# A change to a kernel

A Trainium2 kernel in Tile. Each change is traced through the code before it is run; then its result is given, and at the end why.

## The inputs

From the reference program:

~~~python
D_MODEL = 1024
BATCH = 1
SEQ = 128
DEPTH = 1
DEC_BATCH = 1
DEC_SEQ = 1024
PAST_LEN = 128
GRID_W = 64
GLA_HEADS = 4
GLA_DK = D_MODEL // 16
GLA_DV = D_MODEL // 8
GLA_LOWRANK = 16
GLA_GATE_NORM = 16.0
HGRN_HEADS = 4
HGRN_EXPAND = D_MODEL // 8
HGRN_DV = D_MODEL // 8
GLA_KW = GLA_HEADS * GLA_DK
GLA_VW = GLA_HEADS * GLA_DV
HGRN_KW = HGRN_HEADS * HGRN_EXPAND
HGRN_VW = HGRN_HEADS * HGRN_DV
IN_SIZES = (GLA_KW, GLA_KW, GLA_VW, GLA_VW, 2 * GLA_LOWRANK, HGRN_KW, 2 * HGRN_KW, HGRN_VW, HGRN_VW)
IN_WIDTH = GLA_KW * 2 + GLA_VW * 2 + 2 * GLA_LOWRANK + HGRN_KW * 3 + HGRN_VW * 2
FFN_HIDDEN = ((8 * D_MODEL // 3 + 127) // 128) * 128
CONV_W = 3
CHUNK = 16
EPS = 1e-6
kernel_name = 'hybrid_gla_hgrn2_diffusion_step'
_drawn_inputs = setup_inputs
def setup_inputs(seed: int = 0) -> dict:
    key = jax.random.key(seed)
    ks = jax.random.split(key, 24)
    n = lambda i, shape: jax.random.normal(ks[i], shape, jnp.float32)
    return {
        'x_prompt': n(0, (BATCH, SEQ, D_MODEL)),
        'x_sample': n(1, (DEC_BATCH, DEC_SEQ, D_MODEL)),
        'state_gla': 0.5 * n(2, (DEC_BATCH, DEPTH, 2, GLA_HEADS, GLA_DK, GLA_DV)),
        'state_hgrn': 0.5 * n(3, (DEC_BATCH, DEPTH, 2, HGRN_HEADS, HGRN_EXPAND, HGRN_DV)),
        'c': n(4, (DEC_BATCH, D_MODEL)),
        'c_ctx': n(5, (D_MODEL,)),
        'w_ada': 0.5 * D_MODEL ** -0.5 * n(6, (DEPTH, D_MODEL, 6 * D_MODEL)),
        'b_ada': 0.02 * n(7, (DEPTH, 6 * D_MODEL)),
        'norm1': 1.0 + 0.02 * n(8, (DEPTH, D_MODEL)),
        'norm2': 1.0 + 0.02 * n(9, (DEPTH, D_MODEL)),
        'w_in': D_MODEL ** -0.5 * n(10, (DEPTH, D_MODEL, IN_WIDTH)),
        'w_gla_up': GLA_LOWRANK ** -0.5 * n(11, (DEPTH, 2, GLA_LOWRANK, GLA_KW)),
        'b_gla': 0.1 * n(12, (DEPTH, 2, GLA_KW)),
        'hgrn_lb': 0.5 * n(13, (DEPTH + 1, 2, HGRN_KW)),
        'gla_norm': 1.0 + 0.02 * n(14, (DEPTH, GLA_DV)),
        'hgrn_norm': 1.0 + 0.02 * n(15, (DEPTH, HGRN_DV)),
        'w_out': D_MODEL ** -0.5 * n(16, (DEPTH, D_MODEL, D_MODEL)),
        'w_ffn_up': D_MODEL ** -0.5 * n(17, (DEPTH, D_MODEL, 2 * FFN_HIDDEN)),
        'ffn_conv': (CONV_W * CONV_W) ** -0.5 * n(18, (DEPTH, CONV_W, CONV_W, 2 * FFN_HIDDEN)),
        'b_ffn_conv': 0.02 * n(19, (DEPTH, 2 * FFN_HIDDEN)),
        'w_ffn_down': FFN_HIDDEN ** -0.5 * n(20, (DEPTH, FFN_HIDDEN, D_MODEL)),
        'final_norm': 1.0 + 0.02 * n(21, (D_MODEL,)),
    }
def setup_inputs(seed=0):
    import zlib
    import numpy as np
    out = dict(_drawn_inputs(seed))
    spreads = {}
    factors = {'state_gla': 8.0,
     'state_hgrn': 7.513,
     'norm2': 8.0,
     'gla_norm': 8.0,
     'hgrn_norm': 8.0,
     'b_ffn_conv': 8.0,
     'final_norm': 2.749}
    for name, (base, spread) in spreads.items():
        noise = np.random.default_rng([zlib.crc32(name.encode()), seed]).standard_normal(out[name].shape)
        drawn = base * np.exp(spread * noise) if base else spread * noise
        out[name] = __import__('jax').numpy.asarray(drawn.astype(out[name].dtype))
    for name, factor in factors.items():
        out[name] = (out[name] * factor).astype(out[name].dtype)
    return out
~~~

## The kernel

This version passes the check below. Parts that the changes do not touch are left out, as marked.

~~~python
from contextlib import ExitStack, nullcontext
from itertools import chain
import concourse.bass as bass
import concourse.tile as tile
from concourse import mybir
from concourse._compat import with_exitstack
F32 = mybir.dt.float32
F32R = mybir.dt.float32r
BF16 = mybir.dt.bfloat16
U8 = mybir.dt.uint8
AF = mybir.ActivationFunctionType
ALU = mybir.AluOpType
PSUM = bass.MemoryType.PSUM
DRAM = bass.MemoryType.DRAM
P = 128
D = 1024
# ... lines 17 to 19 left out
KT = 8
BL = 384
NHID = 22
NPAIR = 11
HID = 2816
GRID = 64
# ... lines 26 to 33 left out
def flat(t):
    n = len(t.shape)
    if n == 2:
        return t
    names = " ".join("abcdef"[: n - 1])
    return t.rearrange(f"p {names} -> p ({names})")
@with_exitstack
def kernel_body(ctx: ExitStack, tc: tile.TileContext, ins, outs, stop=None):
    nc = tc.nc
    y_prompt, y_sample, new_gla, new_hgrn = outs
    def pool(stack, name, bufs, space=None, side=None):
        kw = {} if space is None else {"space": space}
        if side is not None:
            kw["side"] = side
        return stack.enter_context(tc.tile_pool(name=name, bufs=bufs, reuse_waits="tile", **kw))
# ... lines 49 to 55 left out
    es_w = ExitStack()
# ... lines 57 to 59 left out
    dram = pool(ctx, "dram", 1, DRAM)
    masks = mixc.tile([P, 7, P], U8, name="masks")
    low_masks = mixc.tile([P, NLOW, LB], U8, name="low_masks")
    ident = const.tile([P, P], F32, name="ident")
    mhalf = const.tile([P, 1], F32, name="mhalf")
    nc.gpsimd.memset(mhalf, -0.5)
    one_c = const.tile([P, 1], F32, name="one_c")
    nc.gpsimd.memset(one_c, 1.0)
    scr_merged = [[dram.tile([P, 2, 2, BL], F32, name=f"scr_m{p}_{b}") for b in range(3)] for p in range(4)]
    scr_wo = [dram.tile([P, 2, D], F32, name=f"scr_wo{f}") for f in range(8)]
    scr_x1 = [dram.tile([P, D], F32, name=f"scr_x1_{t}") for t in range(NTILE)]
    scr_pre = [dram.tile([P, D], F32, name=f"scr_pre_{t}") for t in range(6)]
    scr_lr = [dram.tile([P, BL], F32, name=f"scr_lr{b}") for b in range(3)]
# ... lines 73 to 79 stand in the diff
    slots = {"w": [wpa], "raw": [rawp], "n": 0, "fixed": None, "raws": []}
    def turn(key):
        slots["n"] += 1
        return slots[key][slots["n"] // 2 % len(slots[key])]
    def next_raw():
        slots["raws"].append(slots["raws"].pop(0))
        return slots["raws"][-1]
    def load_w(srcs, shape, eng):
        if slots["fixed"]:
            raw = next_raw()
            hi, lo = slots["fixed"].pop(0)
            slots["fixed"].append((hi, lo))
# ... lines 92 to 105 left out
    def split_w_out(f):
        for i, t in enumerate(load_w(w_out[f * P : (f + 1) * P, :], [D], nc.gpsimd)):
            nc.gpsimd.dma_start(scr_wo[f][:, i, :], t.bitcast(F32))
    def reload_w_out(f):
        slots["n"] += 1
        wp = turn("w")
        hi = wp["h"].tile([P, D], F32R, name="wh", tag="wh")
        lo = wp["l"].tile([P, D], F32R, name="wl", tag="wl")
# ... lines 114 to 118 left out
    def w_rows(wap, r, eng):
        return load_w(wap[r * P : (r + 1) * P, :], [D], eng)
# ... lines 121 to 173 left out
    lo_t, hi_t, lo_f, hi_f = slice(0, 512), slice(512, NS), slice(0, 512), slice(512, D)
    def row(c, fs):
        return w_down[c * P : (c + 1) * P, fs]
    PRODUCTS = {
        1: lambda j: (scr_g[2 * j][:, lo_t], row(2 * j, lo_f)),
        2: lambda j: (scr_g[2 * j + 1][:, lo_t], row(2 * j + 1, lo_f)),
        3: lambda j: (scr_s[j][:, 3], row(2 * j + 1, hi_f)),
# ... lines 181 to 194 left out
    for f in range(NHID):
# ... lines 196 to 219 left out
    es_ps1 = ExitStack()
# ... lines 221 to 225 left out
    es_h = ExitStack()
    hp = pool(es_h, "h1", 48, side="right")
    es1 = ExitStack()
    pjp = pool(es1, "pj", 13)
    es0 = ExitStack()
# ... lines 231 to 239 left out
    def load_bias(gi, g):
# ... lines 241 to 243 left out
        for v in range(2):
            dst = bass.AP(t.tensor, t.offset + v * pitch, [[32 * pitch, 4], [1, 512]])
            nc.scalar.dma_start(dst, ins["b_ada"][0, gi * 2048 : (gi + 1) * 2048].rearrange("(j n) -> j n", j=4))
# ... lines 247 to 267 left out
    def ada_cols(g, js, dst):
# ... lines 269 to 271 left out
        for jj, j in enumerate(js):
            nc.vector.tensor_copy(dst[:, 4 * jj : 4 * jj + 4, :], pt[:, :, 32 * j : 32 * j + 2])
# ... lines 274 to 277 left out
    for nm, ap, n in (
        ("norm1", ins["norm1"].rearrange("o (k p) -> (o k) p", p=P), 8),
        ("norm2", ins["norm2"].rearrange("o (k p) -> (o k) p", p=P), 8),
        ("b_gla", ins["b_gla"].rearrange("o d (k p) -> (o d k) p", p=P), 4),
        ("lb", ins["hgrn_lb"].rearrange("l d (k p) -> (l d k) p", p=P), 16),
        ("gla_norm", ins["gla_norm"], 1),
# ... lines 284 to 291 left out
    def load_x(t):
        x_in[t] = (xp if t > 5 else wap_).tile([P, D], F32, name="xt", tag="xt" if t > 5 else "wa")
        nc.sync.dma_start(x_in[t], x_src(t))
    def rstd_of(sq_pool, x, tag, junk=None):
        if junk is None:
            junk = sq_pool.tile([P, D], BF16, name="junk", tag="junk" + tag, bufs=1)
        st = sq_pool.tile([P, 2], F32, name="st", tag="st" + tag, bufs=4)
        nc.scalar.activation(junk, x, AF.Square, accum_out=st[:, 0:1])
        nc.vector.tensor_scalar(st[:, 0:1], st[:, 0:1], 1.0 / D, EPS, op0=ALU.mult, op1=ALU.add)
# ... lines 301 to 306 left out
    for i in range(2):
# ... lines 308 to 310 left out
        for v in range(2):
            dst = bass.AP(t.tensor, t.offset + v * pitch, [[32 * pitch, 2], [1, 512]])
            nc.scalar.dma_start(
                dst, ins["b_ada"][0, 0:2048].rearrange("(j h n) -> h j n", j=2, h=2)[i]
# ... lines 315 to 319 left out
        for kt in range(KT):
# ... lines 321 to 349 left out
    s1 = [mixc.tile([P, 4, 2], F32, name=f"s1_{i}") for i in range(2)]
    b1 = [mixc.tile([P, 4, 2], F32, name=f"b1_{i}") for i in range(2)]
    def ada_first(i):
# ... lines 353 to 357 left out
        for v in range(2):
            nc.vector.scalar_tensor_tensor(
                s1[i][:, :, v],
# ... lines 361 to 380 left out
    def modulate(g, xns, s, b, hi, lo, psum, tpool, lo_eng, each=None, t_act=(), kts=range(KT)):
        for kt in kts:
            pool_, tag = psum[kt % len(psum)]
            pt = pool_.tile([P, BL], F32, name="x", tag=tag)
            for i in range(3):
                nc.tensor.transpose(pt[:, i * P : (i + 1) * P], xns[i][:, kt * P : (kt + 1) * P], ident)
            t = tpool.tile([P, BL], F32, name="tt", tag="tt")
            parts = [(0, BL, 1)] if g < 2 else [(0, 2 * P, 1), (2 * P, BL, 0)]
            for c0, c1, v in parts:
                if kt in t_act:
                    nc.scalar.activation(
                        t[:, c0:c1], pt[:, c0:c1], AF.Identity, scale=s(kt, v), bias=b(kt, v)
                    )
                    continue
                nc.vector.tensor_scalar(
                    t[:, c0:c1], pt[:, c0:c1], s(kt, v), b(kt, v), op0=ALU.mult, op1=ALU.add
                )
            h_, l_ = hi(kt, g), lo(kt, g)
            for (c0, c1, hp_), (_, _, lp_) in zip(h_, l_):
                nc.scalar.activation(hp_, t[:, c0:c1], AF.Copy)
                split_lo(lo_eng[kt % len(lo_eng)], lp_, t[:, c0:c1], hp_)
# ... lines 402 to 409 left out
        for kt in range(KT):
# ... lines 411 to 416 left out
    def evac(ps, nm, scale=1.0):
# ... lines 418 to 421 left out
    for g in (2, 1, 0):
# ... lines 423 to 425 left out
        xns = [x_in[t] for t in range(3 * g, 3 * g + 3)]
# ... lines 427 to 437 left out
        for i in range(2):
            if g == 2 and i == 1:
                ada_first(1)
            modulate(
                g,
                xns,
                lambda k, v: s1[k // 4][:, k % 4, v : v + 1],
# ... lines 445 to 473 left out
    es0.close()
    s2 = const.tile([P, KT, 2], F32, name="s2")
    b2 = const.tile([P, KT, 2], F32, name="b2")
    gate1, conv_c, last_head, w_late, again = {}, [], [], {}, {}
# ... lines 478 to 494 left out
        for kt in range(KT):
# ... lines 496 to 505 left out
        for kt in range(KT):
# ... lines 507 to 515 left out
    def cols_steps(into, nm, scale=1.0):
# ... lines 517 to 546 left out
    for n in range(6):
# ... lines 548 to 551 left out
        u.heads = [(0, 64), (64, P)] if u.gla else [(0, P)]
        u.q, u.k, u.f, u.bb = {}, {}, {}, {}
        u.v, u.g = [], [{} for _ in u.heads]
# ... lines 555 to 557 left out
    es_wo, es_t = ExitStack(), ExitStack()
    def fill_steps():
        es_h.close()
        late = again["late"] = pool(ctx, "late", 1, side="right")
        mh7 = late.tile([P, 3, 2, BL], F32R, name="mh7", tag="mh7")
        conv_c.append(late.tile([P, 396], F32, name="convc"))
        gate1[1] = late.tile([P, D], F32, name="gate1_1", tag="gate")
        last_head.extend(mh7[:, b] for b in range(3))
        wop = again["wo"] = pool(es_wo, "wo", 4, side="right")
        mht = pool(es_t, "mht", 3, side="right")
        mhs = pool(es_t, "mhs", 1, side="right")
        evp = pool(es_t, "ev", 2, side="right")
# ... lines 570 to 573 left out
        def load_merged(b, p):
            if p < 3:
                t = mht.tile([P, 2, 2, BL], F32R, name="mh", tag="mh")
# ... lines 577 to 584 left out
        for f in range(3, 7):
            t = wop.tile([P, 2, D], F32R, name="wo", tag="wo")
# ... lines 587 to 591 left out
        ada_cols("C", (0, 1), s2)
        for v in range(2):
            nc.vector.scalar_tensor_tensor(
                s2[:, :, v], s2[:, :, v], one_c[:, 0:1], vcol[:, col["norm2"] : col["norm2"] + 8], op0=ALU.add, op1=ALU.mult
            )
        for j in range(2):
# ... lines 598 to 600 left out
            nc.scalar.activation(gate1[1][:, j * 512 : (j + 1) * 512], pt, AF.Copy)
        gate = gate1[1]
        for b in range(2):
# ... lines 604 to 606 left out
            for i in range(3):
                t = 3 * b + i
                xs = flat(vp.tile([P, NTILE, P], F32, name="v", tag="v"))
                nc.sync.dma_start(xs[:, 0:D], x_src(t))
                ts_ = slice(i * P, (i + 1) * P)
                for half in range(2):
                    cs = slice(half * 512, (half + 1) * 512)
                    ps = ps_mm.tile([P, 512], F32, name="mm", tag="mm")
                    for f in range(7):
# ... lines 616 to 620 left out
                        if f == 6:
                            e = evp.tile([P, 512], F32, name="ev", tag="ev")
                            nc.vector.tensor_tensor(e, ps, gate[:, cs], op=ALU.mult)
# ... lines 624 to 626 left out
                if t == 0:
                    cv = ins["ffn_conv"].rearrange("o a b (k p) -> (o a b k) p", p=P)
                    cr = flat(vp.tile([P, NTILE, P], F32, name="v", tag="v"))
# ... lines 630 to 645 left out
    def part_cols(into, nm, scale=1.0):
# ... lines 647 to 649 left out
    def part_g(n):
        u = groups[n]
        for i in range(len(u.heads)):
# ... lines 653 to 659 left out
        for into, nm in ((m.f, "fj"), (m.bb, "bj"), (m.q, "qj")):
# ... lines 661 to 686 left out
    def gates(u, b):
# ... lines 688 to 723 left out
        k0 = flat(sp.tile([P, 3, P], F32, name="k0", tag="S"))
        nc.gpsimd.tensor_tensor(k0, k[:, 0, :], k[:, 1, :], op=ALU.add)
        return fb, k, k0
    def levels(u, b, fb, k, k0):
        q = u.q[b]
        Q = qp.tile([P, 2, BL], F32, name="Q", tag="Q")
        Qf_, kf_, ff_ = flat(Q), flat(k), flat(fb)
        nc.vector.tensor_tensor(Q, fb, q.unsqueeze(1).to_broadcast([P, 2, BL]), op=ALU.mult)
        S = [sp.tile([P, 3, P], F32, name="S", tag="S") for _ in u.heads]
# ... lines 733 to 743 left out
        def update(lev):
# ... lines 745 to 752 left out
            t2 = aps(ff_, 2 * h - 1, [[BL, 2], [2 * h, NB]])
            nc.vector.tensor_tensor(t2, t2, aps(ff_, h - 1, [[BL, 2], [2 * h, NB]]), op=ALU.mult)
# ... lines 755 to 765 left out
        def burst(*parts):
            widths = [LB << max(lev - NLOW, 0) for lev, _, _ in parts]
            pss = [ps_lv.tile([P, 3 * sum(widths)], F32, name="lv", tag="lv") for _ in u.heads]
# ... lines 769 to 773 left out
            with tc.high_priority(offset=BURST_AHEAD):
                for (lev, keys, src), got in zip(parts[::-1], strips[::-1]):
                    for i in range(3):
                        for j in range(P // LB):
                            js = slice(j * LB, (j + 1) * LB)
                            for ps, (r0, r1) in zip(got, u.heads):
# ... lines 780 to 827 left out
    def state_steps(u, b, k):
        tl = u.tot[b]
        for i in (2, 1, 0):
# ... lines 831 to 837 left out
            kts = ktp.tile([P, 2, P], F32, name="kt", tag="kt")
# ... lines 839 to 841 left out
            for d in need:
                for v, (r0, r1) in zip(u.v, u.heads):
# ... lines 844 to 868 left out
    def out_first(u, i, b):
        r0, r1 = u.heads[i]
# ... lines 871 to 881 left out
    def out_norm(u, po):
        on = (pjp if u is groups[5] else op_).tile([P, 3, P], F32, name="on", tag="pj" if u is groups[5] else "on")
        ss = sm.tile([P, 2, 3], F32, name="ss", tag="ss")
        for j in range(3):
            nc.scalar.activation(on[:, j, :], po[:, j, :], AF.Square, accum_out=ss[:, 0, j : j + 1])
# ... lines 887 to 891 left out
    def out_inter(u, b):
        Q = u.res[b][1]
        pos_ = [ps_o.tile([P, 3, P], F32, name="o", tag="o") for _ in u.heads]
        for j in range(2 if b == 2 else 3):
            c = 3 * b + j
            for d, st in ((1, u.stf[c]), (0, u.stb[c])):
                for po, (r0, r1) in zip(pos_, u.heads):
# ... lines 899 to 915 left out
    def out_second(u, i, b, on):
# ... lines 917 to 919 left out
        rs = flat(on)
# ... lines 921 to 925 left out
        if u is groups[2] or u is groups[4]:
            hi = flat(vp.tile([P, NTILE, P], F32R, name="hi", tag="v"))[:, 0:BL]
# ... lines 928 to 947 left out
        before = None
# ... lines 949 to 972 left out
    def ada_load(spare=False):
        if ada_todo:
            g, kt, half = ada_todo.pop(0)
            if spare:
                piece = flat(vp.tile([P, NTILE, P], F32, name="v", tag="v"))[:, 0:1024]
# ... lines 978 to 980 left out
            n0 = "ABC".index(g) * 2048
# ... lines 982 to 984 left out
    def ada_product():
        if not ada_open:
            return
        g, kt, half, piece = ada_open.pop(0)
# ... lines 989 to 999 left out
        if kt == KT - 1 and half == 1:
            modr[g] = rawp.tile([P, 512], F32, name="modr", tag="raw")
            load_bias("ABC".index(g), g)
# ... lines 1003 to 1064 left out
        while it.next is not None:
            it.step(it.next[0])
            tail += 1
            stream(GOALS[6] + REST_COLS * tail / 13, anchor["mm"])
    drain(steps)
    while ada_todo or ada_open:
        ada_load()
        ada_product()
    ran = {}
    def run(eng, fn):
        if ran.get("free"):
            return fn()
# ... lines 1077 to 1090 stand in the diff
                )
        def split(nm, place, keep):
            hi = fbp.tile([P, 512], F32R, name="up_hi", tag="fb")
            lo = fbp.tile([P, 512], F32R, name="up_lo", tag="fb") if keep else r[place].bitcast(F32R)
# ... lines 1095 to 1101 stand in the diff
        split("21", "21", True)
        in_place("22", "21", "22", ALU.add)
        split("11", "11", True)
        in_place("21", "11", "21", ALU.subtract)
        split("s3", "21", False)
        in_place("11", "22", "11", ALU.subtract)
        split("s1", "22", False)
        split("12", "12", True)
# ... lines 1110 to 1116 stand in the diff
    es_ps1.close()
    wpb = {"h": pool(es_w, "wh2", 1), "l": pool(es_w, "wl2", 1)}
    slots["w"] = [wpb]
    pos.update(end=n_out, slots=2)
    es_ps2 = ExitStack()
    ps_u = pool(es_ps2, "ps_u", 3, PSUM)
    ps_p = pool(es_ps2, "ps_p", 2, PSUM)
    es_e = ExitStack()
    acce = pool(es_e, "acce", 1, side="right")
    accs = {i: acce.tile([P, NT], F32, name=f"acc{i}") for i in (0, 2)}
    es_h2 = ExitStack()
    HB = {"h": {}, "l": {}}
    h2a = pool(es_h2, "h2a", 1, side="right")
    for nm in ("b11", "b21"):
        for x in "hl":
            HB[x][nm] = h2a.tile([P, 4, 512], F32R, name=f"{nm}{x}")
    RAW = {
        (i, j): h2a.tile([P, 4, 512], F32, name=f"rb{i}{j}", tag=f"r{i}{j}") for j in (1, 0) for i in range(2)
    }
    convc = conv_c[0]
    w_late[0] = next_w()
    es2 = ExitStack()
    xnq = pool(es2, "xn2", 1)
    xbq = pool(es2, "xb", 1)
    mbq = pool(es2, "mb", 1)
# ... lines 1142 to 1149 stand in the diff
            rr = 32 * j + v
            run("pe", lambda: mm(pt, ident[:, rr : rr + 1].to_broadcast([P, P]), modr["B"], start=True, stop=True))
            run("act", lambda: nc.scalar.activation(t[:, half * 512 : (half + 1) * 512], pt, AF.Copy))
    def scaled(kt, v, dst, src):
        if kt % 2:
            run("act", lambda: nc.scalar.activation(
                dst, src, AF.Identity, scale=s2[:, kt, v : v + 1], bias=b2[:, kt, v : v + 1]
            ))
        else:
            run("dve", lambda: nc.vector.tensor_scalar(
                dst, src, s2[:, kt, v : v + 1], b2[:, kt, v : v + 1], op0=ALU.mult, op1=ALU.add
            ))
    pieces = (slice(0, 256), slice(256, 512))
    tmp = {i: accs[i][:, 0:1024].rearrange("p (k n) -> p k n", k=4) for i in accs}
    tt = nc.vector.tensor_tensor
    def rb(i, j, n):
        return RAW[i, j][:, :, pieces[n]]
    def token_sum(out, a, b):
        run("dve", lambda: tt(out, a, b, op=ALU.subtract))
    def half_hi(nm, n, raw):
        run("act", lambda: nc.scalar.activation(HB["h"][nm][:, :, pieces[n]], raw, AF.Copy))
# ... lines 1171 to 1177 stand in the diff
        if t in X_IN:
            q = xaq if X_IN[t] == "xa" else xbq
            xts[t] = q.tile([P, D], F32, name="xt2", tag=X_IN[t])
        else:
            xts[t] = rawp.tile([P, D], F32, name="xt2", tag="raw")
        nc.sync.dma_start(xts[t], scr_pre[t] if t < 6 else x_src(t))
    def load_mh(t):
        mh = mhs_[t] = mhq.tile([P, 7, 2, P], F32R, name="mh", tag=f"mh{t % 2}")
        cs = slice((t - 6) * P, (t - 5) * P)
# ... lines 1187 to 1207 stand in the diff
        def fn():
            for i in range(3):
                last = nc.tensor.transpose(pt[:, i * P : (i + 1) * P], xns[3 * g + i][:, kt * P : (kt + 1) * P], ident)
            return last
        run("pe", fn)
    def modulate3(g, kt):
        k, kk, pt = kt // 4, kt % 4, turned[g, kt]
        if g == 0:
            scaled(kt, 1, RAW[k, 0][:, kk, 0:BL], pt)
        else:
            scaled(kt, 1, RAW[k, 0][:, kk, BL:512], pt[:, 0:P])
            scaled(kt, 1, RAW[k, 1][:, kk, 0:256], pt[:, P:BL])
    def turn2(k2):
        pt = turned[2, k2] = ps_p.tile([P, 2, 256], F32, name="x", tag="x")
        def fn():
            for h in range(2):
                kt = 2 * k2 + h
                for i in range(2):
                    last = nc.tensor.transpose(pt[:, h, i * P : (i + 1) * P], xns[6 + i][:, kt * P : (kt + 1) * P], ident)
            return last
        run("pe", fn)
    def modulate2(kt):
        scaled(kt, 1, RAW[kt // 4, 1][:, kt % 4, 256:512], turned[2, kt // 2][:, kt % 2, :])
    def turn_prompt():
        for q in range(2):
            pt = turned["p", q] = ps_p.tile([P, 4, P], F32, name="x", tag="x")
            def fn():
                for j in range(4):
                    kt = 4 * q + j
                    last = nc.tensor.transpose(pt[:, j, :], xns[8][:, kt * P : (kt + 1) * P], ident)
                return last
            run("pe", fn)
    def modulate_prompt(kt):
        scaled(kt, 0, again["p"][:, kt, :], turned["p", kt // 4][:, kt % 4, :])
    def head7(t):
        us[t] = ps_u.tile([P, D], F32, name="u", tag="u")
        ts_ = slice(t % 3 * P, (t % 3 + 1) * P)
        def fn():
            for n, (a, wi) in enumerate(((0, 0), (0, 1), (1, 0))):
                for cs in (slice(0, 512), slice(512, D)):
                    last = mm(
                        us[t][:, cs], last_head[t // 3][:, a, ts_], w_late[7][wi][:, cs], start=(n == 0), stop=(n == 2)
                    )
            return last
        run("pe", fn)
    HEADS = {6: (1, 2, 3, 4, 5, 6, 7, 0), 7: (0, 1, 2, 3, 4, 5, 6, 7), 8: (7, 3, 4, 5, 6, 1, 2, 0)}
    def heads(t, n0, n1):
        if n0 == 0:
            us[t] = ps_u.tile([P, D], F32, name="u", tag="u")
        def product(at):
            f = HEADS[t][at]
            for n, (a, wi) in enumerate(((0, 0), (0, 1), (1, 0))):
                lhs = last_head[2][:, a, (t - 6) * P : (t - 5) * P] if f == 7 else mhs_[t][:, f, a, :]
                for cs in (slice(0, 512), slice(512, D)):
                    last = mm(
                        us[t][:, cs], lhs, w_late[f][wi][:, cs], start=(at + n == 0), stop=(at == 7 and n == 2)
                    )
            return last
        for at in range(n0, n1):
            run("pe", lambda: product(at))
    load_mh(6)
    for t in range(4):
        load_xt(t)
# ... lines 1271 to 1276 left out
    square(0)
    mult(1)
    head7(4)
    stat(0)
    norm(0)
    load_xt(4)
# ... lines 1283 to 1285 left out
    square(1)
    mult(3)
    heads(6, 0, 4)
    stat(1)
    norm(1)
    load_xt(5)
    add(2)
    square(2)
    mult(4)
    stat(2)
    norm(2)
    load_xt(6)
    add(3)
    square(3)
    add(4)
    for kt in range(0, KT, 2):
        turn3(0, kt)
        turn3(0, kt + 1)
        heads(6, 4 + kt // 2, 5 + kt // 2)
        modulate3(0, kt)
        modulate3(0, kt + 1)
# ... lines 1307 to 1326 stand in the diff
    for kt in range(0, KT, 2):
        turn3(1, kt)
        turn3(1, kt + 1)
# ... lines 1330 to 1386 stand in the diff
    es_w.close()
    wup = pool(ctx, "wup", 1)
    ra = wup.tile([P, 2072], F32, name="ra")[:, 24:2072].rearrange("p (s k c) -> p s k c", s=4, k=4)
    sr = wup.tile([P, 4, 4, P], F32, name="sr")
    again["p"] = sr[:, 2:4].rearrange("p s k c -> p (s k) c")
    W = {k: wup.tile([P, 9, 4, P], F32R, name=f"wu{k}") for k in "hl"}
    es3 = ExitStack()
# ... lines 1394 to 1405 stand in the diff
            r2, r1 = [now["s1"], before22], [now["s4"], now["21"]]
            new = dict(zip(("21", "22"), r2 if x % 2 == 0 else r2[::-1]))
            new.update(zip(("11", "12"), r1 if x < 2 else r1[::-1]))
            if (new["21"] < new["11"]) == (new["22"] < new["12"]):
                new.update(s1=now["11"], s4=now["s2"], s2=now["12"], s3=now["s3"])
                yield new
    def free_slot(plan):
        return plan[-2]["22"] if len(plan) > 1 else 1
    def last_pairs(plan):
        u = plan[-1]
        free = (set(range(9)) - set(u.values())).pop()
        return [sorted(x) for x in ((u["s1"], free), (u["s4"], u["21"]), (u["11"], u["s2"]), (u["12"], u["s3"]))]
    def plan_slots(plan):
        if len(plan) == NHID:
# ... lines 1420 to 1424 left out
    SLOT = plan_slots([dict(zip(("21", "22", "11", "12", "s1", "s4", "s2", "s3"), (6, 7, 4, 0, 3, 8, 2, 5)))])
    def sorted_by_slot(c, names):
        return sorted(names, key=lambda nm: SLOT[c][nm])
    def at(c, nm):
        if nm in ("11", "12", "21", "22"):
            row = nm[0]
            return ra[:, 2 * (row == "2") + sorted_by_slot(c, (row + "1", row + "2")).index(nm)]
        return sr[:, 0 if nm == "s1" else 3 if nm == "s3" else 1 + sorted_by_slot(c, ("s4", "s2")).index(nm)]
    def load_row(c, row):
        for half in range(2):
            c0 = c * P if row == 1 else HID + c * P
            nc.sync.dma_start(
                at(c, f"{row}{half + 1}"),
                w_up[half * 512 : (half + 1) * 512, c0 : c0 + P].rearrange("(k p) c -> p k c", p=P),
            )
    def split_slots(c, names, eng, both=False):
        names = sorted_by_slot(c, names)
        ss = [SLOT[c][nm] for nm in names]
        t = ra if names[0][0] in "12" else sr
        first = {"11": 0, "12": 0, "21": 2, "22": 2, "s1": 0, "s4": 1, "s2": 1, "s3": 3}[names[0]]
        raw = flat(t[:, first : first + len(ss)])
        dims = [[1, 512]] if len(ss) == 1 else [[(ss[1] - ss[0]) * 512, 2], [1, 512]]
        hi, lo = (aps(flat(W[k]), ss[0] * 512, dims) for k in "hl")
        if len(ss) == 2:
            raw = raw.rearrange("p (s n) -> p s n", s=2)
        first = nc.scalar.activation(hi, raw, AF.Copy)
        last = split_lo(eng, lo, raw, hi)
        return (first, last) if both else last
    def weight_sums(c, eng):
        r = {nm: at(c, nm) for nm in SLOT[c]}
        eng.tensor_tensor(r["s1"], r["21"], r["22"], op=ALU.add)
        eng.tensor_tensor(r["s2"], r["s1"], r["11"], op=ALU.subtract)
        eng.tensor_tensor(r["s4"], r["12"], r["s2"], op=ALU.subtract)
        return eng.tensor_tensor(r["s3"], r["11"], r["21"], op=ALU.subtract)
    def up_product(dst, c, a, b, start, stop):
        n = 0
        for kt in range(4):
            for x, y in (("h", "h"), ("h", "l"), ("l", "h")):
                last = mm(
                    dst,
                    w_slot(c, a, x)[:, kt, :],
                    HB[y][b][:, kt, :],
                    start=(start and n == 0),
                    stop=(stop and n == 11),
                    skip_group_check=True,
                )
                n += 1
        return last
    W0 = again["late"].tile([P, 2, 2, 4, P], F32R, name="w0", tag="mh7")
    W0 = {x: W0[:, i] for i, x in enumerate("hl")}
    def w_slot(c, nm, x):
# ... lines 1476 to 1502 stand in the diff
            token_sum(tmp[n], rb(1, 1, n), rb(0, 1, n))
        new_tiles("t3", 0)
    def prompt_work():
        for kt in range(KT):
            modulate_prompt(kt)
        run("act", lambda: nc.scalar.activation(HB["h"]["p"], again["p"], AF.Copy))
        run("dve", lambda: split_lo(nc.vector, HB["l"]["p"], again["p"], HB["h"]["p"]))
# ... lines 1510 to 1516 stand in the diff
        for n in range(2):
            half_hi("t4", n, tmp[2 + n])
            half_lo("t4", n, tmp[2 + n])
    token_work()
    HB["h"]["p"] = again["late"].tile([P, KT, P], F32R, name="ph", tag="gate")
    copies = {"u2": u2p5[:, 0], "p5": u2p5[:, 1], "p1": p1_t}
    def conv_tiles(c):
        if c < 2:
            ab = (2 * c, 2 * c + 1)
        elif c % 2 == 0:
            ab = (used[c - 2][1], used[c - 1][1])
# ... lines 1528 to 1559 left out
    def conv_rows(u, ch, acc, ra=0, rb=NROW):
        wc = lambda t: convc[:, t * 44 + ch : t * 44 + ch + 1]
        bc = vcol[:, col["conv_b"] + ch : col["conv_b"] + ch + 1]
        nc.scalar.activation(
            acc[:, ra * GRID : rb * GRID], u[:, ra * GRID : rb * GRID], AF.Identity, bias=bc, scale=wc(4)
# ... lines 1565 to 1567 left out
        for dy in (-1, 0, 1):
            for dx in (-1, 0, 1):
                if dy == 0 and dx == 0:
                    continue
                r0, r1 = max(ra, -dy), min(rb, NROW - dy)
                c0, c1 = max(0, -dx), min(GRID, GRID - dx)
                o = a3[:, r0:r1, c0:c1]
                last = nc.vector.scalar_tensor_tensor(
                    o,
                    u3[:, r0 + dy : r1 + dy, c0 + dx : c1 + dx],
# ... lines 1578 to 1583 left out
    def conv_prompt(pp, ch, acc):
# ... lines 1585 to 1587 left out
        for dx in (-1, 1):
            c0, c1 = max(0, -dx), min(P, P - dx)
            o = acc[:, NS + c0 : NS + c1]
            nc.vector.scalar_tensor_tensor(
                o, pp[:, c0 + dx : c1 + dx], wc(3 + dx + 1), o, op0=ALU.mult, op1=ALU.add
            )
    u, pks = {}, {}
    def chained(fn):
        run("pe", fn)
    def copy(nm, src):
        nc.scalar.activation(copies[nm], src, AF.Copy)
    def up(c, p):
# ... lines 1600 to 1603 left out
        chained(
            {
                1: lambda: up_product(X, c, "11", "b11", True, False),
                2: lambda: up_product(Z, c, "12", "b21", True, True),
                3: lambda: up_product(Y, c, "s4", "b22", False, True),
                4: lambda: up_product(X, c, "22", "t4", False, True),
                5: lambda: up_product(Y, c, "s1", "t1", True, False),
                6: lambda: up_product(X, c, "s2", "t2", False, False),
                7: lambda: up_product(X, c, "s3", "t3", False, False),
# ... lines 1613 to 1620 left out
    def up_prompt(c, half):
        pk = pks[c]
        a, b = sorted(SLOT[c][f"{row}{half + 1}"] for row in (1, 2))
        def products():
            for kt in range(4):
                for n, (h, x) in enumerate((("h", "h"), ("h", "l"), ("l", "h"))):
                    last = mm(
                        pk,
                        HB[h]["p"][:, 4 * half + kt, :],
                        aps(flat(W[x]), a * 512 + kt * P, [[(b - a) * 512, 2], [1, P]]),
# ... lines 1631 to 1636 left out
    def prompt_columns(c):
        pp = ps_p.tile([P, 2, P], F32, name="x", tag="x")
        def turned():
# ... lines 1640 to 1642 left out
        chained(turned)
        up_first = SLOT[c]["21"] < SLOT[c]["11"]
# ... lines 1645 to 1660 left out
    for c in range(NHID + 1):
        n = c + 1 if c + 1 < NHID else None
        if c < NHID:
            acc[c] = conv_tiles(c)
            u[c] = [ps_u.tile([P, NS], F32, name="u", tag="u")]
        if c == 0:
            u[0].append(ps_u.tile([P, NS], F32, name="u", tag="u"))
            for p in (1, 2):
                up(0, p)
        if c < NHID:
            up(c, 5)
        if c == 0:
            prompt_work()
        if c > 0:
            prompt_columns(c - 1)
            up(c - 1, 4)
            second_half(c - 1)
# ... lines 1678 to 1685 stand in the diff
            up(c, 3)
            u[c].append(ps_u.tile([P, NS], F32, name="u", tag="u"))
            up(c, 1)
        pks[c] = ps_p.tile([P, 2 * P], F32, name="x", tag="x")
        if c > 0:
            up_prompt(c, 0)
        up(c, 6)
        if c == 0:
# ... lines 1694 to 1702 stand in the diff
        nc.vector.tensor_tensor(F[:, 512:NS], F[:, 512:NS], copies["u2"], op=ALU.add)
        if c == 0:
            up(c, 7)
        up_prompt(c, 1)
        if c == 0:
            late = again["late"].tile([P, 2304], F32, name="late", tag="mh7")
            ss_t = late[:, 0:2048].rearrange("p (i n) -> p i n", i=4)
# ... lines 1710 to 1726 stand in the diff
    es3.close()
    es_ps2.close()
    ps_d = [pool(ctx, f"ps_d{i}", 2, PSUM) for i in range(4)]
    ps_b, ps_c = (ps_d[1], ps_d[3]), (ps_d[0], ps_d[2])
    wpc = pool(ctx, "wh3", 1, side="right")
    slots["fixed"] = [tuple(flat(W[k][:, a : a + 2]) for k in "hl") for a, _ in last_pairs(SLOT)]
    slots["fixed"] += [tuple(wpc.tile([P, D], F32R, name=f"w{k}{i}") for k in "hl") for i in range(3)]
    slots["raws"] = [flat(t[:, 2 * i : 2 * i + 2]) for t in (ra, sr) for i in range(2)]
    slots["raws"] += [wpc.tile([P, D], F32, name=f"raw{i}") for i in range(2)]
    pos.update(end=len(seq), slots=6)
    gpp = pool(ctx, "gph", 1)
# ... lines 1738 to 1742 left out
    fn = gpp.tile([P, D], F32, name="fn")
# ... lines 1744 to 1748 left out
    def make_gates():
        for v in (1, 0):
            gate2[v] = gpp.tile([P, D], F32, name=f"gate2_{v}")
# ... lines 1752 to 1757 left out
    g_ph = gpp.tile([P, NHID, P], F32R, name="g_ph")
    g_pl = gpp.tile([P, NHID, P], F32R, name="g_pl")
    ys, sq = {}, {}
    def split_prompt():
        for c0 in range(0, NHID, 8):
            n = min(8, NHID - c0)
            raw = next_raw()[:, 0 : n * P].rearrange("p (c t) -> p c t", c=n)
            for i in range(n):
                nc.sync.dma_start(raw[:, i, :], scr_g[c0 + i][:, NS:NT])
            cs = slice(c0, c0 + n)
            nc.scalar.activation(g_ph[:, cs], raw, AF.Copy)
            split_lo(nc.vector, g_pl[:, cs], raw, g_ph[:, cs])
    def load_y(t):
        ys[t] = yp.tile([P, D], F32, name=f"y{t}", tag=f"y{4 if t == 8 else t}")
# ... lines 1772 to 1779 left out
    def square(t, half):
        junk = ep.tile([P, 512], BF16, name="junk2", tag="junk2")
        nc.scalar.activation(junk, ys[t][:, HF[half]], AF.Square, accum_out=sq[t][:, half : half + 1])
    def finish(t, first):
        y, q = ys[t], sq[t]
        last = 1 - first
        nc.vector.tensor_scalar(q[:, 2:3], q[:, first : first + 1], 1.0 / D, EPS, op0=ALU.mult, op1=ALU.add)
        nc.vector.scalar_tensor_tensor(
            q[:, 2:3], q[:, last : last + 1], 1.0 / D, q[:, 2:3], op0=ALU.mult, op1=ALU.add
# ... lines 1789 to 1797 left out
    def load_norm():
        with tc.issue_after(anchor["load"].ins):
            nc.sync.dma_start(fn, ins["final_norm"].rearrange("(o d) -> o d", o=1).to_broadcast([P, D]))
# ... lines 1801 to 1830 left out
    def with_copy(t, half, src, into, op):
        def done(i):
# ... lines 1833 to 1835 left out
            square(t + i, half)
# ... lines 1837 to 1840 left out
    product(yb, True, True, with_copy(0, 0, yb, p1, ALU.add), beside=beside)
# ... lines 1842 to 1844 left out
    for c in range(NHID):
# ... lines 1846 to 1848 left out
        for n, (a, w) in enumerate(((g_ph, hi), (g_ph, lo), (g_pl, hi))):
            for half in range(2):
                mm(yb[half], a[:, c, :], w[:, HF[half]], start=(c == 0 and n == 0), stop=(c == NHID - 1 and n == 2))
    for half in range(2):
        add_gated(8, half, yb[half])
        square(8, half)
# ... lines 1855 to 1861 left out
    def last_tokens(i):
        add_gated(4 + i, 0, xb[i])
        square(4 + i, 0)
        finish(4 + i, 1)
    product(xb, False, True, last_tokens)
    def first_tokens(i):
        add_gated(i, 1, yb[i])
        square(i, 1)
# ... lines 1870 to 1905 left out
def kernel(**inputs):
    import numpy as np
    import concourse.bacc as bacc
    from concourse.bass_utils import run_bass_kernel_spmd as run
# ... lines 1910 to 1914 left out
    r = run(nc, [{f"in_{n}_dram": a for n, a in arrays.items()}], core_ids=[0])
    return tuple(r.results[0][f"out_{i}_dram"] for i in range(len(_OUTS)))
~~~

## The check

Each version is built for the chip and then run in the instruction-level simulator with its race detector on. The run must end, and the outputs must be finite and agree with the reference within bounds. A version can fail by a data race, a semaphore race, a deadlock, NaN or inf, wrong values, a read of memory that it has not written, or a refusal by the build. The simulator fills memory that was never written with NaN and refuses most reads of bytes that still belong to an earlier tile. Tile gives a tile its slot at its first write; tiles of one tag take their slots in the order in which the code first writes them, while other ready work may be reordered; a deadlock over slots is found when the kernel is built.

## Change 1, to the kernel above

~~~diff
--- before.py
+++ after.py
@@ -73,7 +73,7 @@
     scr_mod = {g: dram.tile([P, 512], F32, name=f"scr_mod{g}") for g in "BC"}
     scr_g = [dram.tile([P, NT], F32, name=f"scr_g{c}") for c in range(NHID)]
     scr_s = [dram.tile([P, 4, 512], F32, name=f"scr_s{j}") for j in range(NPAIR)]
-    scr_up = [dram.tile([P, 8, 512], F32, name=f"scr_up{x}") for x in "hl"]
+    scr_up = [[dram.tile([P, 8, 512], F32, name=f"scr_up{c}{x}") for x in "hl"] for c in range(2)]
     scr_t = [dram.tile([NPAIR, P, 512], F32, name=f"scr_t{i}") for i in range(4)]
     def x_src(t):
         return ins["x_prompt"][0] if t == 8 else ins["x_sample"][0, t * P : (t + 1) * P, :]
@@ -1077,14 +1077,14 @@
         with tc.issue_after(ran[eng].ins) if eng in ran else nullcontext():
             ran[eng] = fn()
     UP0 = ("11", "12", "21", "22", "s1", "s2", "s4", "s3")
-    def prepare_up():
+    def prepare_up(c):
         r = {}
         for row in (1, 2):
             t = rawp.tile([P, 2, 512], F32, name="up0", tag="raw")
             for half in range(2):
                 nm = f"{row}{half + 1}"
                 r[nm] = t[:, half]
-                c0 = (row - 1) * HID
+                c0 = (row - 1) * HID + c * P
                 nc.sync.dma_start(
                     r[nm].rearrange("p (k c) -> p k c", k=4),
                     w_up[half * 512 : (half + 1) * 512, c0 : c0 + P].rearrange("(k p) c -> p k c", p=P),
@@ -1095,7 +1095,7 @@
             run("act", lambda: nc.scalar.activation(hi, r[place], AF.Copy))
             run("dve", lambda: split_lo(nc.vector, lo, r[place], hi))
             for i, t in enumerate((hi, lo)):
-                nc.gpsimd.dma_start(scr_up[i][:, UP0.index(nm)], t.bitcast(F32))
+                nc.gpsimd.dma_start(scr_up[c][i][:, UP0.index(nm)], t.bitcast(F32))
         def in_place(to, a, b, op):
             run("dve", lambda: nc.vector.tensor_tensor(r[to], r[a], r[b], op=op))
         split("22", "22", True)
@@ -1110,7 +1110,8 @@
         in_place("12", "12", "11", ALU.subtract)
         split("s2", "11", False)
         split("s4", "12", False)
-    prepare_up()
+    for c in range(2):
+        prepare_up(c)
     es1.close()
     es_t.close()
     modr.clear()
@@ -1142,8 +1143,9 @@
     modr["B"] = mbq.tile([P, 704], F32, name="modrB")[:, 0:512]
     nc.sync.dma_start(modr["B"], scr_mod["B"])
     xaq = pool(es2, "xa", 1)
-    x4q = pool(es2, "x4", 1)
-    mhq = pool(es2, "mh", 1)
+    es2b = ExitStack()
+    x4q = pool(es2b, "x4", 1)
+    mhq = pool(es2b, "mh", 1)
     def gate_bc(t, js, v):
         for half, j in enumerate(js):
             pt = ps_p.tile([P, 512], F32, name="x", tag="x")
@@ -1171,7 +1173,7 @@
     def half_lo(nm, n, raw):
         hi, lo = HB["h"][nm][:, :, pieces[n]], HB["l"][nm][:, :, pieces[n]]
         run("dve", lambda: split_lo(nc.vector, lo, raw, hi))
-    us, xts, xns, sts, mhs_, turned = {}, {}, {}, {}, {}, {}
+    us, xts, xns, sts, mhs_, turned, gated = {}, {}, {}, {}, {}, {}, {}
     X_IN = {2: "xa", 3: "xb", 6: "xa", 7: "xb", 8: "xa"}
     X_OUT = ["n0", "n1", "n2", "n3", "n4", "n2", "n0", "n1", "n3"]
     def load_xt(t):
@@ -1187,21 +1189,26 @@
         for p in range(4):
             n = 2 if p < 3 else 1
             nc.sync.dma_start(mh[:, 2 * p : 2 * p + n].bitcast(F32), scr_merged[p][2][:, 0:n, :, cs])
-    def mult(t):
+    def new_xn(t):
         q = {"n3": xaq, "n4": x4q}.get(X_OUT[t], xnq)
         xns[t] = q.tile([P, D], F32, name="xn2", tag=X_OUT[t])
-        run("dve", lambda: tt(xns[t], us[t], gate1[0 if t == 8 else 1], op=ALU.mult))
+        return xns[t]
+    def mult(t):
+        gated[t] = us[t] if t > 4 else new_xn(t)
+        run("dve", lambda: tt(gated[t], us[t], gate1[0 if t == 8 else 1], op=ALU.mult))
     def add(t):
-        run("dve", lambda: tt(xts[t], xns[t], xts[t], op=ALU.add))
+        run("dve", lambda: tt(xts[t], gated[t], xts[t], op=ALU.add))
         nc.gpsimd.dma_start(scr_x1[t], xts[t])
     def square(t):
         sts[t] = accs[0][:, 1024 + 2 * t : 1026 + 2 * t]
-        run("act", lambda: nc.scalar.activation(xns[t], xts[t], AF.Square, accum_out=sts[t][:, 0:1]))
+        run("act", lambda: nc.scalar.activation(gated[t], xts[t], AF.Square, accum_out=sts[t][:, 0:1]))
     def stat(t):
         st = sts[t]
         run("dve", lambda: nc.vector.tensor_scalar(st[:, 0:1], st[:, 0:1], 1.0 / D, EPS, op0=ALU.mult, op1=ALU.add))
         nc.gpsimd.tensor_tensor(st[:, 1:2], st[:, 0:1], mhalf[:, 0:1], op=ALU.pow)
     def norm(t):
+        if t > 4:
+            new_xn(t)
         run("act", lambda: nc.scalar.activation(xns[t], xts[t], AF.Copy, scale=sts[t][:, 1:2]))
     def turn3(g, kt):
         pt = turned[g, kt] = ps_p.tile([P, BL], F32, name="x", tag="x")
@@ -1307,20 +1314,18 @@
         if kt == 0:
             stat(3)
             norm(3)
+            mult(5)
         if kt == 2:
             square(4)
+            add(5)
         if kt == 4:
             stat(4)
             norm(4)
-    mult(5)
-    add(5)
-    square(5)
+            square(5)
     stat(5)
+    norm(5)
     half_hi("b11", 0, rb(0, 0, 0))
-    norm(5)
-    half_lo("b11", 0, rb(0, 0, 0))
     half_hi("b21", 0, rb(1, 0, 0))
-    half_lo("b21", 0, rb(1, 0, 0))
     load_mh(8)
     load_xt(7)
     heads(7, 0, 2)
@@ -1330,57 +1335,71 @@
         heads(7, 2 + kt // 2, 3 + kt // 2)
         for k in range(2):
             modulate3(1, kt + k)
-        if kt == 0:
+        if kt == 2:
+            half_lo("b11", 0, rb(0, 0, 0))
+        if kt == 4:
             mult(6)
             add(6)
             square(6)
-        if kt == 2:
-            stat(6)
-            norm(6)
-            load_xt(8)
     heads(7, 6, 8)
-    token_sum(tmp[0], rb(0, 1, 0), rb(0, 0, 0))
+    stat(6)
+    norm(6)
+    load_xt(8)
+    half_lo("b21", 0, rb(1, 0, 0))
     half_hi("b11", 1, rb(0, 0, 1))
-    token_sum(tmp[2], rb(1, 1, 0), tmp[0])
-    half_hi("b21", 1, rb(1, 0, 1))
-    half_lo("b11", 1, rb(0, 0, 1))
-    half_lo("b21", 1, rb(1, 0, 1))
     mult(7)
     add(7)
     square(7)
+    token_sum(tmp[0], rb(0, 1, 0), rb(0, 0, 0))
+    half_hi("b21", 1, rb(1, 0, 1))
     stat(7)
     norm(7)
-    heads(8, 0, 5)
+    token_sum(tmp[2], rb(1, 1, 0), tmp[0])
+    half_lo("b11", 1, rb(0, 0, 1))
+    half_lo("b21", 1, rb(1, 0, 1))
+    heads(8, 0, 4)
     wot = again["wo"]
     for nm in ("b22", "t2"):
         for x in "hl":
             HB[x][nm] = wot.tile([P, 4, 512], F32R, name=f"{nm}{x}", tag="wo")
+    gate1[0] = again["late"].tile([P, D], F32, name="gate1_0", tag="gate")
+    gate_bc(gate1[0], (0, 1), 0)
     half_hi("b22", 0, rb(1, 1, 0))
     half_lo("b22", 0, rb(1, 1, 0))
+    heads(8, 4, 5)
     turn2(0)
     turn2(1)
-    heads(8, 5, 6)
-    turn2(2)
-    turn2(3)
-    heads(8, 6, 8)
+    heads(8, 5, 7)
     modulate2(0)
     modulate2(1)
     modulate2(2)
     modulate2(3)
+    turn2(2)
+    turn2(3)
+    heads(8, 7, 8)
     half_hi("t2", 0, tmp[2])
-    half_lo("t2", 0, tmp[2])
+    token_sum(rb(0, 0, 1), rb(0, 1, 1), rb(0, 0, 1))
     modulate2(4)
     modulate2(5)
     modulate2(6)
     modulate2(7)
-    gate1[0] = again["late"].tile([P, D], F32, name="gate1_0", tag="gate")
-    gate_bc(gate1[0], (0, 1), 0)
-    ran["free"] = True
+    es2b.close()
+    es_t1 = ExitStack()
+    h2t1 = pool(es_t1, "h2t1", 1, side="right")
+    p1_t = h2t1.tile([P, 512], F32, name="cp1")
+    for x in "hl":
+        HB[x]["t1"] = h2t1.tile([P, 4, 512], F32R, name=f"t1{x}")
     mult(8)
     add(8)
+    half_hi("t1", 0, tmp[0])
+    half_hi("t1", 1, rb(0, 0, 1))
     square(8)
+    half_lo("t1", 0, tmp[0])
     stat(8)
+    half_lo("t1", 1, rb(0, 0, 1))
+    half_hi("b22", 1, rb(1, 1, 1))
     norm(8)
+    ran["free"] = True
     turn_prompt()
     ran["free"] = False
     es2.close()
@@ -1394,12 +1413,9 @@
     accp = pool(es3, "acc", 1)
     accs.update({i: accp.tile([P, NT], F32, name=f"acc{i}") for i in (1, 3)})
     tmp.update({i: accs[i][:, 0:1024].rearrange("p (k n) -> p k n", k=4) for i in (1, 3)})
-    h2t = pool(es_h2, "h2t", 1, side="right")
+    h2t = pool(es_t1, "h2t", 1, side="right")
     u2p5 = h2t.tile([P, 2, 512], F32, name="u2p5")
     HB["l"]["p"] = h2t.tile([P, KT, P], F32R, name="pl")
-    p1_t = h2t.tile([P, 512], F32, name="cp1")
-    for x in "hl":
-        HB[x]["t1"] = h2t.tile([P, 4, 512], F32R, name=f"t1{x}")
     gs = {}
     def next_slots(now, before22):
         for x in range(4):
@@ -1476,27 +1492,26 @@
         if c == 0 and nm[0] == "1":
             return W0[x][:, int(nm[1]) - 1]
         return W[x][:, SLOT[c][nm]]
-    def load_first(dst, nm):
+    def load_first(c, nm):
         for i, x in enumerate("hl"):
-            nc.sync.dma_start(flat(dst[x]).bitcast(F32), scr_up[i][:, UP0.index(nm)])
-    for nm in ("11", "12"):
-        load_first({x: W0[x][:, int(nm[1]) - 1] for x in "hl"}, nm)
-    load_row(1, 2)
-    load_row(1, 1)
-    for nm in ("s1", "s2", "s4", "22", "21", "11", "s3", "12"):
-        load_first({x: W[x][:, SLOT[0][nm]] for x in "hl"}, nm)
+            nc.sync.dma_start(flat(w_slot(c, nm, x)).bitcast(F32), scr_up[c][i][:, UP0.index(nm)])
+    def next_weights(c, names):
+        if c == 1:
+            for nm in names:
+                load_first(c, nm)
+        else:
+            split_slots(c, names, nc.gpsimd)
+    for nm in ("11", "12", "s1", "s2", "s4", "22", "21", "s3"):
+        load_first(0, nm)
+    load_row(2, 2)
+    load_row(2, 1)
     def new_tiles(nm, i):
         for x, j in (("h", 0), ("l", 1)):
             HB[x][nm] = h2a.tile([P, 4, 512], F32R, name=f"{nm}{x}", tag=f"r{i}{j}")
     def token_work():
-        token_sum(tmp[1], rb(0, 1, 1), rb(0, 0, 1))
-        token_sum(tmp[3], rb(1, 1, 1), tmp[1])
+        token_sum(tmp[3], rb(1, 1, 1), rb(0, 0, 1))
         half_hi("t2", 1, tmp[3])
-        half_hi("t1", 0, tmp[0])
-        half_hi("t1", 1, tmp[1])
-        half_lo("t1", 0, tmp[0])
-        half_lo("t1", 1, tmp[1])
-        half_hi("b22", 1, rb(1, 1, 1))
+        half_lo("t2", 0, tmp[2])
         half_lo("t2", 1, tmp[3])
         half_lo("b22", 1, rb(1, 1, 1))
         for n in range(2):
@@ -1510,7 +1525,6 @@
         for n in range(2):
             half_hi("t3", n, tmp[n])
             half_lo("t3", n, tmp[n])
-        run("dve", lambda: weight_sums(1, nc.vector))
         for n in range(2):
             token_sum(tmp[2 + n], rb(1, 0, n), tmp[2 + n])
         new_tiles("t4", 1)
@@ -1678,8 +1692,8 @@
         if c == NHID:
             break
         if n:
-            split_slots(n, ("21", "22"), nc.gpsimd)
-            if n + 1 < NHID:
+            next_weights(n, ("21", "22"))
+            if 2 < n + 1 < NHID:
                 load_row(n + 1, 2)
         if c > 0:
             up(c, 2)
@@ -1694,9 +1708,9 @@
             up(c, 3)
             up_prompt(c, 0)
         if n:
-            split_slots(n, ("s1",), nc.gpsimd)
-            split_slots(n, ("11", "12"), nc.gpsimd)
-            if n + 1 < NHID:
+            next_weights(n, ("s1",))
+            next_weights(n, ("11", "12"))
+            if 2 < n + 1 < NHID:
                 load_row(n + 1, 1)
         F, S = u[c]
         nc.vector.tensor_tensor(F[:, 0:512], F[:, 0:512], copies["p1"], op=ALU.add)
@@ -1710,17 +1724,18 @@
             pt_t = late[:, 2048:2304]
         nc.scalar.activation(pt_t, pks[c], AF.Copy)
         if c > 0 and n:
-            split_slots(n, ("s2", "s4"), nc.gpsimd)
+            next_weights(n, ("s2", "s4"))
         if c > 0:
             up(c, 7)
         nc.vector.tensor_tensor(S[:, 512:NS], S[:, 0:512], copies["p5"], op=ALU.add)
         anchor["conv"] = conv_rows(F, c, acc[c][0])
         if c == 0:
-            split_slots(n, ("s2", "s4"), nc.gpsimd)
+            next_weights(n, ("s2", "s4"))
         if n:
-            split_slots(n, ("s3",), nc.gpsimd)
+            next_weights(n, ("s3",))
             if n + 1 < NHID:
                 weight_sums(n + 1, nc.gpsimd)
+    es_t1.close()
     es_h2.close()
     es_e.close()
     es_wo.close()
~~~

### Trace

1. Hunks in order.
- `scr_up` becomes two pairs of DRAM tiles [P, 8, 512], indexed by chunk c.
- `prepare_up(c)`: column offset gains `c * P`, stores go to `scr_up[c][i]`, and it runs for c = 0, 1 (tags "raw", "fb").
- Pools `x4`, `mh` move to the new stack `es2b`.
- `gated`, `new_xn`: for t > 4, `mult`, `add` and `square` work in the PSUM tile `us[t]` (pool `ps_u`, 3 slots, tag "u"). `xns[t]` is created in `norm`.
- Token phase reordered. `gate1[0]` (tag "gate") is built earlier. `rb(0, 0, 1)` is overwritten in place. Pool `h2t1` on `es_t1` holds `cp1`, `t1h`, `t1l`.
- `h2t` moves to `es_t1`.
- `load_first(c, nm)` targets `w_slot`. `next_weights` is new, `load_row(2, ·)` is hoisted, and `tmp[1]` leaves the start of `token_work`.
- `weight_sums(1, nc.vector)` is removed.
- Main loop: `next_weights`, guards `2 < n + 1`, and `es_t1.close()`.

2. `prepare_up`. For c = 1, row 2, `c0 = 2816 + 128 = 2944`, so it reads columns 2944:3072 of 5632. This equals `HID + c * P` in `load_row`. The eight `split` calls ("22", "21", "11", "s3", "s1", "12", "s2", "s4") fill all eight `UP0` indices of both `scr_up[c]` tiles. Each pass takes two "raw" tiles, and their last readers are the stores of that pass, so pass 1 waits only on pass 0's stores.

3. PSUM operands for t > 4. `us[t]` is [P, 1024] fp32, which is 4 KiB, or two banks.
- `mult`: `tt(us[t], us[t], gate)` has one PSUM tensor input, one SBUF input and an fp32 PSUM output over the same elements. The Trainium skill, "PSUM — Partial Sum Buffer", allows VectorE at most one tensor input from PSUM and only 4-byte writes there, and both limits hold.
- `add`: `tt(xts[t], us[t], xts[t])` again has one PSUM input.
- `square`: ScalarE writes fp32 junk of 1024 elements into `us[t]`, with `accum_out` in SBUF `accs[0]`. It reads `xts[t]`, written by `add(t)`, so it follows the last VectorE read of `us[t]` and the two engines do not meet in a bank.
- Written-bits: engine writes leave them alone. The next tile in the slot opens each bank with `start=(at + n == 0)` for both `cs`, so the junk is overwritten.

4. Does the longer life of `us[t]` close a slot cycle? At `heads(6, 0, 4)`, tiles 4 and 6 hold slots. `mult(4)` frees tile 4's slot. `head7(5)` is in left-out lines 1283 to 1285 or nearby and is not printed. `us[7]` needs one of three slots: tile 4 is free after `mult(4)`, with 5 and 6 live. `us[8]` opens at `heads(8, 0, 4)`, after `square(5)`, `square(6)` and `square(7)` in code order. Each of those waits only on earlier work in its chain.

5. Tags of `X_OUT`. Tile 5 takes "n2" at `norm(5)`, after the g = 0 loop whose `turn3(0, 7)` is the last reader of `xns[2]`. `mult(5)` at kt = 0 no longer writes "n2", which is what lets it move into that loop. Tiles 6 and 7 take "n0" and "n1" at their norms, also after g = 0. Tile 8 takes "n3" at `norm(8)`, after `turn3(1, 7)` has released `xns[3]`. `turn3(1, ·)` reads `xns[5]` after `norm(5)`, `turn2` follows `norm(7)`, and `turn_prompt` follows `norm(8)`. `load_xt(8)` on "xa" stands after `norm(6)`, the last engine reader of `xts[6]`.

6. RAW columns. `rb(·, 0, 0)` is columns 0:256, written in g = 0. g = 1 writes `RAW[k, 0][..., 384:512]` and `RAW[k, 1][..., 0:256]`. `half_lo("b11", 0, ...)` at kt = 2 reads only 0:256 of `RAW[0, 0]`, which is complete. `rb(0, 0, 1)` and `rb(0, 1, 0)` are read after the g = 1 loop. `token_sum(rb(0, 0, 1), rb(0, 1, 1), rb(0, 0, 1))` needs `RAW[0, 1]` columns 256:512 for kt 0 to 3, and `modulate2(0)` to `modulate2(3)` stand before it. The old contents of `rb(0, 0, 1)` are read by `half_hi("b11", 1, ...)` and `half_lo("b11", 1, ...)`, both earlier. `half_hi("b22", 1, rb(1, 1, 1))` follows `modulate2(7)`.

7. `token_work`. `tmp[3] = rb(1, 1, 1) - rb(0, 0, 1)` gives the old value, since `rb(0, 0, 1)` now holds what `tmp[1]` held. `token_sum(tmp[n], rb(1, 1, n), rb(0, 1, n))` overwrites `tmp[0]` after `half_lo("t1", 0, tmp[0])` and writes `tmp[1]` before t3 reads it. `new_tiles("t3", 0)` takes tags r00 and r01 after their last readers. `half_lo("t2", 0, tmp[2])` precedes the overwrite of `tmp[2]`. Every hi precedes its lo, for t1, t2, b22, b11 and b21, in both pieces.

8. Tag "gate" and `ps_p` (2 slots). `gate1[0]` needs `gate1[1]` released. Its last reader is `mult(7)`, earlier on the "dve" chain and independent of the new copies. `gate_bc` takes two "x" tiles after `modulate3(1, 6)` and `modulate3(1, 7)` have freed both. `turn2(0)` waits for the ScalarE gate copies, which are ahead of it. `turn2(2)` waits for `modulate2(0)` and `modulate2(1)`, both written before it. `mult(8)` follows `heads(8, 7, 8)`, where `at == 7` stops the group.

9. Tag "wo". The b22 and t2 tiles reuse four slots whose weights `heads(8, ·)` reads in the order (7, 3, 4, 5, 6, 1, 2, 0). The first two slots need positions 1 and 2, inside `heads(8, 0, 4)`. `t2h` needs position 3. `t2l` is now first written in `token_work`, after position 4. The first-write order b22h, b22l, t2h, t2l is kept. The binding of these tiles to `w_late` is not printed.

10. Pool nesting. `x4` and `mh` are the last printed pools on `es2`'s side and close first. `mhs_[8]` is last read in `heads(8, 7, 8)`, before `es2b.close()`. On the right side `h2t1` opens above `h2a`, `h2t` above it, and `es_t1.close()` precedes `es_h2.close()`. Space: `h2t1` takes 2048 + 2 × 8192 = 18432 bytes per partition. The closed pools free 2 × 7168 + 4096 = 18432 bytes. The peak in this phase is therefore unchanged, and later the same tiles exist as before.

11. Weight slots. For c = 0, "11" and "12" go to `W0`, and the other six go to slots 3, 2, 8, 7, 6, 5. The removed loads of "11" and "12" filled `W` slots 4 and 0. Does anything read those at c = 0? `up_prompt(0, half)` does: `a, b = sorted(SLOT[c][f"{row}{half + 1}"] ...)` gives (4, 6) for half 0 and (0, 7) for half 1, and the moving operand is `aps(flat(W[x]), a * 512 + kt * P, ...)`. It reads `W` directly, not `w_slot`.

12. Who writes slots 4 and 0 first? `SLOT[1]` comes from `next_slots` with `before22 = 1`. "21" and "22" take {3, 1}, "11" and "12" take {8, 6}, `s1 = 4`, `s4 = 2`, `s2 = 0`, `s3 = 5`. In trip c = 0, `next_weights(1, ("21", "22"))` writes slots 3 and 1. Then `up_prompt(c, 0)` runs, just ahead of `next_weights(n, ("s1",))`, the first write to slot 4. Columns 2048:2560 of `wuh` and `wul` have no writer at that point. Slot 0 is first written by `next_weights(n, ("s2", "s4"))`, after `up_prompt(0, 1)`, so half 1 has the same gap. `wup` opens just after `es_w.close()` and `es2.close()`, so these bytes are either still an earlier tile's or were never written.

13. Remaining loop. `load_row(2, ·)` is hoisted and the guard skips n + 1 = 2. `weight_sums(2)` runs at the end of c = 0, and `split_slots(2, ·)` at c = 1 precedes `load_row(3, ·)`. At c = 20, n = 21 loads nothing further. Chunk 1 receives all eight names by DMA from `scr_up[1]`.

14. Weighing. Steps 2 to 10 and 13 close. Step 12 holds on every schedule: the first matmul of `up_prompt(0, 0)` reads `W["h"]` slot 4 before any write under that name. The expected first failure is a refused read of unwritten or earlier-tile bytes.

Verdict before the run: it reads memory that it has not written, or goes out of bounds (chance of passing: 4 in 100).

### Result

The version read memory that it had not written, or went out of bounds.

~~~text
RuntimeError: Attempt to read data for sbuf tensor wuh_10350 (id: 1024) accessed memory that's potentially conflicting with
  - wl_9581 (line 113, id: 944)
~~~

## Trying a fix

Steps 11 and 12 found it. The message's `wuh_10350` (id 1024) is `W["h"]`, whose slots 4 and 0 chunk 0 no longer loads. The conflicting `wl_9581` (id 944, line 113) is the `lo` tile of `reload_w_out`, which likely held those bytes before `es_w.close()`.

~~~diff
--- before.py
+++ after.py
@@ -1504,4 +1504,7 @@
     for nm in ("11", "12", "s1", "s2", "s4", "22", "21", "s3"):
         load_first(0, nm)
+    for nm in ("11", "12"):
+        for i, x in enumerate("hl"):
+            nc.sync.dma_start(flat(W[x][:, SLOT[0][nm]]).bitcast(F32), scr_up[0][i][:, UP0.index(nm)])
     load_row(2, 2)
     load_row(2, 1)
~~~

The four added DMAs fill slots 4 and 0 of both `W` tiles, so both `up_prompt(0, half)` calls read chunk 0's own weights. Chunk 1's "s1" and "s2" later overwrite these slots, and Tile makes those writes wait for the reads. No tile or byte of space is added. What remains is a race or wrong value in the main loop that the refused read hid. Steps 7 and 13 speak against one. Chance of passing: 82 in 100.

The patched version passed the check.

The pass, which was not run on a chip, bears out the cause: chunk 0's weights reach slots 4 and 0 of both `W` tiles before either `up_prompt(0, half)`, so the fault is cured. The four restored loads give up the change's single loop and none of its reordering. The other six names of chunk 0 and all eight of chunk 1 already go to `W`. The main loop's hunks are not proven one by one.

## Why change 1 failed

The rule is the check's: most reads of bytes that still belong to an earlier tile are refused, this matmul's read among them. `up_prompt` bypasses `w_slot`, so a load into `W0` does not serve it. Before the change these lines were protected by the second load loop, which listed "11" and "12" with `W` as the target.

A chip would be harmed too (not run): by the code, chunk 0's prompt product would multiply stale bytes.

The trace in hindsight. Steps 11 and 12 decided it, and their slot numbers recount correctly. Step 4 undercounts: no printed line between `heads(6, 0, 4)` and `mult(5)` opens `us[5]`, so `head7(5)` stands earlier and tile 5 holds the third slot at `heads(6, 0, 4)`; the step's conclusion is unaffected. Step 3 gives the flag of `heads` for every next tile in the slot, but the `u` tiles of the main loop also follow there, and their products take the flag of `up_product`, `start=(start and n == 0)`. The message settles step 12's open choice: the bytes were an earlier tile's, not fresh. Steps 2, 4 and 9 rested on left-out lines: the slot counts of the "raw" and "fb" tags, the place of `head7(5)`, and the binding of "wo" tiles to `w_late`. The patched version keeps those lines, so in the simulator they raise no fault.

To carry over. When a change folds two load loops into one through an accessor such as `w_slot`, list every destination the old loops wrote. Then check each reader that addresses the underlying tile directly, as `up_prompt` does with `W`, for a write before its first read.
